# A change to a kernel

A Trainium2 kernel in Tile for eight cores. Each change is traced through the code before it is run; then its result is given, and at the end why.

## The inputs

From the reference program:

~~~python
D_MODEL = 1024
BATCH = 1
SEQ = 256
DEPTH = 1
HEAD_DIM = 64
A_HEADS = 8
B_HEADS = 8
N_SELF_HEADS = A_HEADS + B_HEADS
W_A = A_HEADS * HEAD_DIM
W_B = B_HEADS * HEAD_DIM
MOBA_BLOCK = 256
MOBA_TOPK = 3
MOBA_Q_CHUNK = 64
Q_BLOCK = 128
DSA_KV_RANK = 256
IDX_HEADS = 8
IDX_DIM = 32
DSA_TOPK = 256
REL_BUCKETS = 32
REL_MAX_DIST = 128
X_HEADS = 4
W_X = X_HEADS * HEAD_DIM
MEM_LEN = 256
N_GROUPS = 4
EXPERTS_PER_GROUP = 8
N_EXPERTS = N_GROUPS * EXPERTS_PER_GROUP
EXPERT_TOPK = 2
D_EXPERT = 512
MOE_BLOCK = 256
EPS = 1e-6
NEG = -1e30
OFF_AQ = 0
OFF_AK = OFF_AQ + W_A
OFF_AV = OFF_AK + W_A
OFF_BQ = OFF_AV + W_A
OFF_CKV = OFF_BQ + W_B
OFF_IQ = OFF_CKV + DSA_KV_RANK
OFF_IK = OFF_IQ + IDX_HEADS * IDX_DIM
OFF_IW = OFF_IK + IDX_DIM
OFF_GA = OFF_IW + IDX_HEADS
OFF_GB = OFF_GA + D_MODEL
IN_COLS = OFF_GB + D_MODEL
kernel_name = 'hybrid_moba_dsa_hmoe_block'
~~~

The reference program's inputs, by name, type and shape, before any split over the cores:

~~~text
x: bfloat16 [1, 256, 1024]
mem: bfloat16 [1, 256, 1024]
rel_bias: bfloat16 [32, 16]
final_norm: bfloat16 [1024]
norm_mix: bfloat16 [1, 1024]
w_in: bfloat16 [1, 1024, 4648]
ckv_norm: bfloat16 [1, 256]
w_uk: bfloat16 [1, 256, 512]
w_uv: bfloat16 [1, 256, 512]
w_oa: bfloat16 [1, 512, 1024]
w_ob: bfloat16 [1, 512, 1024]
w_out: bfloat16 [1, 1024, 1024]
norm_x: bfloat16 [1, 1024]
mem_norm: bfloat16 [1, 1024]
wq_x: bfloat16 [1, 1024, 256]
wk_x: bfloat16 [1, 1024, 256]
wv_x: bfloat16 [1, 1024, 256]
wo_x: bfloat16 [1, 256, 1024]
norm_moe: bfloat16 [1, 1024]
w_group: bfloat16 [1, 1024, 4]
b_group: bfloat16 [1, 4]
w_router: bfloat16 [1, 1024, 32]
b_router: bfloat16 [1, 32]
w1: bfloat16 [1, 32, 1024, 512]
w3: bfloat16 [1, 32, 1024, 512]
w2: bfloat16 [1, 32, 512, 1024]
~~~

## The kernel

This version passes the check below. Parts that the changes do not touch are left out, as marked.

~~~python
import math
import numpy as np
import ml_dtypes
from concourse import mybir
import concourse.bass as bass
DBG = None
EPS = 1e-6
BF = mybir.dt.bfloat16
F32 = mybir.dt.float32
OP = mybir.AluOpType
ACTF = mybir.ActivationFunctionType
AX = mybir.AxisListType.X
NEG = -1e30
def input_shard_spec():
    e = (None, ("core_a", "core_b", "hbm"), None, None)
    return {"w1": e, "w3": e, "w2": e, "mem": (None, ("core_a", "core_b", "hbm"), None)}
def _t5(dist):
    n = np.maximum(dist, 0)
    nf = np.maximum(n, 1).astype(np.float32)
    large = 16 + (np.log(nf / np.float32(16)) / math.log(8) * 16).astype(np.int32)
    return np.where(n < 16, n, np.minimum(large, 31))
def _consts():
# ... lines 23 to 34 left out
    f["BM2"] = bm2
    f["M32"] = (np.arange(128)[:, None] % 32 == np.arange(128)[None, :] % 32).astype(np.float32)
    f["iota32p"] = np.tile(np.arange(1, 33, dtype=np.float32), (128, 1))
    f["iota32"] = np.tile(np.arange(32, dtype=np.float32), (128, 1))
# ... lines 39 to 48 left out
    for j in range(512):
        if d[j] >= 0:
            oh[int(bk[j]), j] = 1
        else:
            oh[32, j] = NEG
    def pack(dct, dt):
        off, o = {}, 0
        for k, v in dct.items():
            off[k] = (o, v.shape[1])
            o += v.shape[1]
        return np.concatenate(list(dct.values()), 1).astype(dt), off
    return pack(f, np.float32), pack(b, ml_dtypes.bfloat16), oh.astype(ml_dtypes.bfloat16)
def kernel(tc, ins, outs):
    nc = tc.nc
# ... lines 63 to 67 left out
    tt = np.arange(256)
    cm_np = np.where(tt[None, :] <= tt[:, None], 0.0, NEG).astype(np.float32)
    cm_d = nc.inline_tensor(cm_np, name="cm")
    RG = [list(range(8))]
    def dbg(n, ap):
        if DBG is not None:
            DBG(n, ap)
    with tc.sbuf_pool(name="sb", bufs=1) as pool, tc.psum_pool(name="ps", bufs=8) as pp, tc.tile_pool(
        name="dr", bufs=1, space=bass.MemoryType.DRAM
    ) as dp:
        def T(shape, dt, name, tag=None, bufs=1):
            if tag is None:
                return pool.tile(shape, dt, name=name)
            return pool.tile(shape, dt, name=name, tag=tag, bufs=bufs)
        def PS(n, dt=F32):
            p = pp.tile([128, 512], F32, name=n, tag="b", bufs=8)
            return p if dt is F32 else p.bitcast(dt)
        def mm(out, lhsT, rhs, start, stop, tp=None):
            t_.matmul(out, lhsT, rhs, start=start, stop=stop, tile_position=tp, skip_group_check=True)
        r_ck = T([128, 8, 128], BF, "r_ck")
        r_k = T([128, 8, 32], F32, "r_k")
# ... lines 89 to 98 left out
        r_P2 = T([128, 2, 1024], BF, "r_P2")
        s.preload_act_table_set("natural_log_exp_and_others")
        chain = []
        def ld(dst, src, cap=768):
# ... lines 103 to 108 left out
            if i >= 0:
                tc.add_manual_dep(
# ... lines 111 to 116 left out
        def wv(k, *idx):
            w = ins[k][0]
            for a in idx:
                w = w[a]
            return w.rearrange("(c p) f -> p c f", p=128)
        pid = nc.sync.partition_id()
        pidv = nc.vector.partition_id()
# ... lines 124 to 153 left out
        CM = T([32, 256], F32, "CM")
# ... lines 155 to 158 left out
        ld(x[:], ins["x"][0].rearrange("(a q) f -> q a f", q=128), 9999)
        wck = T([128, 8, 256], BF, "wck", "wck", 1)
        ld(wck[:], win[:, :, 2048:2304], 9999)
        for a in range(2):
            nc.sync.dma_start(out=CM[a * 16 : a * 16 + 16, :], in_=cm_d[bass.ds(pid * 16 + a * 128, 16), :])
# ... lines 164 to 169 left out
        def cfx(k):
            o, n = cfo[k]
            return cf[:, o : o + n]
        def cbx(k):
            o, n = cbo[k]
            return cb[:, o : o + n]
        ident, identb = cfx("ident"), cbx("identb")
        ms_cm = tc.manual_schedule()
# ... lines 178 to 183 left out
        with cc_cm as cc, ms_cm:
            sem = list(cc.sems)
            def xchg(i, dst, src, sizes=None, **kw):
                dst = dst[:]
                inc = cc.remote_dma_broadcast_einops(dst, src, remote_sem=sem[i], sizes=sizes, **kw)
                cc.wait_inc(sem[i], inc, acquire=[dst])
            def warm(n):
                pw_ = PS("pwarm")
                for _ in range(n):
                    mm(pw_[:], onesb[:], onesb[:].unsqueeze(1).to_broadcast([128, 4, 128]), True, True)
            def rsq(out, in_, scale=1.0):
                n = out.shape[0]
                s.activation(out, in_, ACTF.Ln, bias=c_eps[0:n, 0:1], scale=scale)
                s.activation(out, out, ACTF.Exp, scale=-0.5)
            def sigm(out, z):
                s.activation(z, z, ACTF.Exp, scale=-1.0)
                s.activation(z, z, ACTF.Ln, bias=c_eps[:, 1:2])
                s.activation(out, z, ACTF.Exp, scale=-1.0)
            def bc(ap, shape, d):
                return ap.unsqueeze(d).to_broadcast(shape)
            pg = PS("pg", BF)
            t_.transpose(pg[:, 0:8], gr0[:], identb[0:8, 0:8])
# ... lines 206 to 224 left out
            gd = dp.tile([128, 2, 384], BF, name="gd")
            pus = []
            for j in range(2):
                pu = PS("pu")
                mm(pu[:, 0:384], relc[:, j, :], OHt[:, 0:384], True, True)
                pus.append(pu)
            prbo = PS("prbo")
            mm(prbo[:, 0:32], rso[:].to_broadcast([32, 128]), ident[0:32, 0:32], True, True)
            rBo = T([128, 32], F32, "rBo")
            s.copy(rBo[:], prbo[:, 0:32])
# ... lines 235 to 247 left out
            def tok(ap):
                return ap.rearrange("p (a r q) -> p a r q", a=2, r=8)
            xs = T([128, 8, 2, 256], BF, "xs", "xs", 1)
            pxs = []
            def x_tr(b2):
                px = PS("px", BF)
                for b in range(2):
                    for a in range(2):
                        t_.transpose(
                            px[:, b * 256 + a * 128 : b * 256 + a * 128 + 128],
                            x[:, a, (b2 * 2 + b) * 128 : (b2 * 2 + b) * 128 + 128],
                            identb,
                        )
                pxs.append(px)
            def x_hi(B):
                s.mul(xs[:, B, 0, :], pxs[B // 2][:, B % 2 * 256 : B % 2 * 256 + 256], gT0[:, B : B + 1])
            def x_lo(B):
                pv = pxs[B // 2][:, B % 2 * 256 : B % 2 * 256 + 256]
                v.scalar_tensor_tensor(xs[:, B, 1, :], pv, gT0[:, B : B + 1], xs[:, B, 0, :], OP.mult, OP.subtract)
            def x_lop(B):
                pv = pxs[B // 2][:, B % 2 * 256 : B % 2 * 256 + 256]
                xf = T([128, 256], F32, f"xf{B}", "t1", 8)
                s.mul(xf[:], pv, gT0[:, B : B + 1])
                g.tensor_tensor(xs[:, B, 1, :], xf[:], xs[:, B, 0, :], OP.subtract)
            pq = PS("pq")
# ... lines 273 to 295 left out
            for h in range(4):
                for c in range(2):
                    o = (h + c) % 4 * 32
                    mm(pS[c][o : o + 32, 0:256], qi[h * 32 : h * 32 + 32, c, :], kv_[h * 32 : h * 32 + 32], True, True, (h * 32, o))
            v.tensor_scalar(rr[:, 0, :], pS[0][:, 0:256], 0.0, wc[:, 0:1], OP.max, OP.mult)
            v.tensor_scalar(rr[:, 1, :], pS[1][:, 0:256], 0.0, wc[:, 1:2], OP.max, OP.mult)
# ... lines 302 to 314 left out
            for c in range(2):
                for i in range(16):
                    b, hl = i // 2, i % 2
                    mm(pc[:, c * 32 : c * 32 + 32], wck[:, b, c * 128 : c * 128 + 128], xso[:, b, hl, :], i == 0, i == 15)
            for B in range(4, 8):
                x_hi(B)
# ... lines 321 to 379 left out
            wq = T([128, 8, 296], BF, "wq", "wi")[:, :, 0:256]
            wox = T([128, 2, 1024], BF, "wox", "wck")
            for i in range(2):
                ld(wq[:, i * 4 : i * 4 + 4], wv("wq_x")[:, i * 4 : i * 4 + 4])
# ... lines 384 to 390 left out
            for b in range(8):
                mm(pqq[0:64, 0:256], wh[:, b, 0:64], xs[:, b, 0, :], b == 0, b == 7, (0, 0))
                mm(pqq[64:128, 0:256], wh[:, b, 192:256], xs[:, b, 0, :], b == 0, False, (0, 64))
            for b in range(8):
                mm(pkk[0:64, 0:256], wh[:, b, 64:128], xs[:, b, 0, :], b == 0, b == 7, (0, 0))
# ... lines 396 to 400 left out
            k = T([128, 256], F32, "k")
            s.mul(qf[0:64, :], pqq[0:64, 0:256], 0.125)
            s.copy(kf[0:64, :], pkk[0:64, 0:256])
            g.tensor_tensor(tok(qa[:]), tok(qf[0:64, :]), rB[0:64], OP.mult)
# ... lines 405 to 413 left out
            def gate_mm(j, lo=0, hi=16):
                if lo == 0:
                    pgas[j] = PS("pga")
                for i in range(lo, hi):
                    b, hl = i % 8, i // 8
                    mm(pgas[j][:, 0:256], wg[:, j, b, :], xs[:, b, hl, :], i == 0, i == 15)
            def gate_z(j):
                z = T([128, 256], F32, f"z{j}", "t1", 8)
                v.tensor_tensor(tok(z[:]), tok(pgas[j][:, 0:256]), rB, OP.mult)
                v.tensor_scalar(z[:], z[:], -44.0, None, OP.max)
                zs.append(z)
            def gate_act(j):
                sigm(gg[:, j], zs[j][:])
# ... lines 427 to 436 left out
            for a in range(2):
                mm(prs[:, a : a + 1], rrow[:, a * 128 : a * 128 + 128], ones[0:1, 0:1], True, True)
            rstd = T([128, 2], F32, "rstd")
            s.copy(rstd[:], prs[:, 0:2])
            for a in range(2):
                s.mul(vA[:, a, :], pva[:, a * 64 : a * 64 + 64], rstd[:, a : a + 1])
            for b in range(8):
                mm(pqq[64:128, 0:256], wh[:, b, 192:256], xs[:, b, 1, :], False, b == 7, (0, 64))
            v.tensor_tensor(tok(q[64:128, :]), tok(pqq[64:128, 0:256]), rB[64:128], OP.mult)
            ckv4 = r_ck[:].rearrange("p r (c l a q) -> p c l a r q", c=2, l=2, a=2)
            for i in range(4):
                c, hl = i // 2, i % 2
                mm(pkk[64:128, 0:256], wu[:, c, 0:64], ckv4[:, c, hl], i == 0, i == 3, (0, 64))
            s.mul(k[64:128, :], pkk[64:128, 0:256], 0.125)
            xchg(4, r_M, mk[:], **AP16)
            s_O = T([128, 2, 256], BF, "s_O")
            pls = {}
            for a in (1, 0):
                n = 128 * (a + 1)
                pl = pls[0, a] = PS("pl")
                mm(pl[:, 0:n], identb, toe[:, 0, a, 0:n], True, False)
                mm(pl[:, 0:n], qa[:, a * 128 : a * 128 + 128], ka[:, 0:n], False, True)
            for a in (1, 0):
                n = 128 * (a + 1)
                pl = pls[1, a] = PS("pl")
                mm(pl[:, 0:n], identb, toe[:, 1, a, 0:n], True, False)
                mm(pl[:, 0:n], q[64:128, a * 128 : a * 128 + 128], k[64:128, 0:n], False, False)
            Ps = {}
            def sm_max(j, a):
                n = 128 * (a + 1)
                pl = pls[j, a]
                nm = T([128, 1], F32, f"nm{j}{a}")
                v.tensor_reduce(nm[:], pl[:, 0:n], AX, OP.max, negate=True)
                P = T([128, 256], BF if j == 0 else F32, f"P{j}{a}", "P", 2)
                sm = T([128, 1], F32, f"sm{j}{a}")
                s.activation(P[:, 0:n], pl[:, 0:n], ACTF.Exp, bias=nm[:], accum_out=sm[:])
                Ps[j, a] = (P, sm)
            def sm_norm(j, a):
                P, sm = Ps[j, a]
                n = 128 * (a + 1)
                v.reciprocal(sm[:], sm[:])
                v.tensor_scalar(P[:, 0:n], P[:, 0:n], sm[:], None, OP.mult)
            PTs = {}
            def sm_tr(j, a):
                dt = BF if j == 0 else F32
                P, _ = Ps[j, a]
                if j not in PTs:
                    PTs[j] = T([128, 2, 256], dt, f"PT{j}", "t2", 4)
                pt = PS("pt", dt)
                n = 128 * (a + 1)
                for b in range(a + 1):
                    t_.transpose(pt[:, b * 128 : b * 128 + 128], P[:, b * 128 : b * 128 + 128], identb if j == 0 else ident)
                (s.copy if j == 0 else v.tensor_copy)(
                    PTs[j][:, 0 : a + 1, a * 128 : a * 128 + 128], pt[:, 0:n].rearrange("p (b t) -> p b t", b=a + 1)
                )
            def pv_out(j):
                sl = slice(64 * j, 64 * j + 64)
                vv = vA if j == 0 else vB
                po = PS("po")
                mm(po[sl, 0:256], vv[:, 0, :], PTs[j][:, 0, :], True, False, (0, 64 * j))
                mm(po[sl, 128:256], vv[:, 1, :], PTs[j][:, 1, 128:256], False, True, (0, 64 * j))
                s.copy(s_O[sl, 0], po[sl, 0:256])
                if j == 1:
                    v.tensor_tensor(s_O[sl, 1], po[sl, 0:256], s_O[sl, 0], OP.subtract)
                    src, dst = s_O[sl].rearrange("p l t -> p (l t)"), r_O[sl].rearrange("p r l t -> p r (l t)")
                else:
                    src, dst = s_O[sl, 0], r_O[sl, :, 0]
                xchg((1, 5)[j], dst, src, repeat="R p f -> S p R f")
# ... lines 505 to 510 left out
            for a in (1, 0):
                n = 128 * (a + 1)
                mm(pls[1, a][:, 0:n], identb, r_M[:, a, 0:n], False, True)
            gate_mm(0, 8, 16)
            sm_norm(0, 1)
# ... lines 516 to 548 left out
            def mem_v():
                pvt = PS("pvt", BF)
                for l in range(2):
                    for c in range(2):
                        t_.transpose(pvt[0:32, (l * 2 + c) * 128 : (l * 2 + c) * 128 + 128], vhl[:, l, c, :], identb)
                s_vm = T([32, 512], BF, "s_vm")
                s.copy(s_vm[:], pvt[0:32, 0:512])
                xchg(3, r_vm, s_vm[:], **AP16)
            def moe_w(k, e, tag=None, load=True):
                shape = [128, 8, 512] if k != "w2" else [128, 4, 1024]
                w = T(shape, BF, f"{k}_{e}", tag)
                for c in range(8 if load else 0):
                    if k == "w2":
                        c, n = c // 2, slice(c % 2 * 512, c % 2 * 512 + 512)
                    else:
                        n = slice(0, 512)
                    ld(w[:, c, n], wv(k, e)[:, c, n], 832)
                return w
            W1, W3, W2 = [None] * 4, [None] * 4, [None] * 4
            W1[0], W3[0] = moe_w("w1", 0), moe_w("w3", 0)
            W1[1], W3[1] = moe_w("w1", 1), moe_w("w3", 1)
            W2[0] = moe_w("w2", 0, "xs")
            W2[1] = moe_w("w2", 1, "wkv")
            W1[2], W3[2] = moe_w("w1", 2), moe_w("w3", 2)
            pkm = PS("pkm")
            mm(pkm[:, 128:160], rmo[:].to_broadcast([32, 128]), ident[0:32, 0:32], True, True)
            rmB = T([128, 32], F32, "rmB")
            s.copy(rmB[:], pkm[:, 128:160])
            psA, psB = PS("psA"), PS("psB")
            for h in range(8):
                mm(psA[:, 0:256], WOc[0:64, h, :], r_O[0:64, h, 0, :], h == 0, h == 7)
            for i in range(16):
                h, hl = i % 8, i // 8
                mm(psB[:, 0:256], WOc[64:128, h, :], r_O[64:128, h, hl, :], i == 0, i == 15)
            m = T([128, 256], F32, "m", "t1", 8)
            mB = T([128, 256], F32, "mB", "t1", 8)
            s_m = T([128, 8, 2, 2, 16], BF, "s_m")
            v.tensor_tensor(m[:], psA[:, 0:256], gg[:, 0], OP.mult)
            v.tensor_tensor(mB[:], psB[:, 0:256], gg[:, 1], OP.mult)
            v.tensor_tensor(m[:], m[:], mB[:], OP.add)
            mv = m[:].rearrange("p (a s q) -> p a s q", a=2, s=8)
            hi = s_m[:, :, 0].rearrange("p s a q -> p a s q")
            s.copy(hi, mv)
            v.tensor_tensor(s_m[:, :, 1].rearrange("p s a q -> p a s q"), mv, hi, OP.subtract)
            xchg(14, r_m, s_m[:].rearrange("p s l a q -> p s (l a q)"), rearrange="R p S f -> S p R f")
            for c in range(4):
                for i in range(16):
                    b, hl = i // 2, i % 2
                    mm(pkm[:, c * 32 : c * 32 + 32], wkv[:, b, c * 128 : c * 128 + 128], mos[:, b, hl, :], i == 0, i == 15)
            s_kv = T([128, 4, 32], F32, "s_kv")
            v.tensor_tensor(s_kv[:], pkm[:, 0:128].rearrange("p (c t) -> p c t", c=4), bc(rmB[:], [128, 4, 32], 1), OP.mult)
            xchg(2, r_km, s_kv[:, 0:2].rearrange("p c t -> p (c t)"), repeat="R p f -> S p R f")
            vhl = T([128, 2, 2, 32], BF, "vhl")
            g.tensor_copy(vhl[:, 0], s_kv[:, 2:4])
            g.tensor_tensor(vhl[:, 1], s_kv[:, 2:4], vhl[:, 0], OP.subtract)
            W1[3] = moe_w("w1", 3, "WO0")
            def resid(w, src, nk, prev, out, go, nm, div):
                xg = T([128, 8, 32], F32, "xg" + nm, "t1", 8)
                xgs = T([128, 8, 2, 32], BF, "xgs" + nm, "xgs", 1)
                sq = T([128, 8, 32], F32, "sq" + nm, "t1", 8)
                pr = PS("pr")
                for hf in range(2):
                    H = slice(hf * 4, hf * 4 + 4)
                    p1 = PS("p1")
                    for nb in range(4):
                        n = (hf * 4 + nb) * 128
                        for i in range(2 * nk):
                            kb, hl = i // 2, i % 2
                            mm(p1[:, nb * 32 : nb * 32 + 32], w[kb // 4][:, kb % 4, n : n + 128], src[:, kb, hl * 32 : hl * 32 + 32], i == 0, i == 2 * nk - 1)
                    v.tensor_tensor(out[:, H], p1[:, 0:128].rearrange("p (b t) -> p b t", b=4), prev[:, H], OP.add)
                    s.activation(sq[:, H], out[:, H], ACTF.Square, scale=1.0 / 32)
                    v.tensor_tensor(xg[:, H], out[:, H], bc(gT[:, go + hf * 4 : go + hf * 4 + 4], [128, 4, 32], 2), OP.mult)
                    v.tensor_copy(xgs[:, H, 0, :], xg[:, H])
                    v.tensor_tensor(xgs[:, H, 1, :], xg[:, H], xgs[:, H, 0, :], OP.subtract)
                    sr = T([128, 32], F32, "sr" + nm)
                v.tensor_reduce(sr[:], sq[:].rearrange("p b t -> p t b"), AX, OP.add)
                mm(pr[:, 0:32], ones[:], sr[:], True, True)
                rb = T([128, 32], F32, "rb" + nm)
                rsq(rb[:], pr[:, 0:32])
                return xg, xgs, sr, rb
            x1 = T([128, 8, 32], F32, "x1")
            _, xgs, _, rb1 = resid(wot, r_m, 8, xoT, x1, 8, "1", None)
            W3[3] = moe_w("w3", 3, "wout0")
            W2[2] = moe_w("w2", 2, "WO1", False)
            W2[3] = moe_w("w2", 3, "wout1", False)
            for nh in range(2):
                for e in (2, 3):
                    for c in range(4):
                        H = slice(nh * 512, nh * 512 + 512)
                        ld(W2[e][:, c, H], wv("w2", e)[:, c, H], 832)
            dbg("x1", x1[:])
            mem_v()
            pqx = PS("pqx")
            for c in range(2):
                for i in range(16):
                    b, hl = i // 2, i % 2
                    mm(pqx[:, c * 32 : c * 32 + 32], wq[:, b, c * 128 : c * 128 + 128], xgs[:, b, hl, :], i == 0, i == 15)
            qx = T([128, 2, 32], F32, "qx")
            v.tensor_tensor(qx[:], pqx[:, 0:64].rearrange("p (c t) -> p c t", c=2), bc(rb1[:], [128, 2, 32], 1), OP.mult)
            QX = T([128, 2, 2, 32], F32, "QX")
            v.tensor_tensor(
                QX[:], bc(qx[:], [128, 2, 2, 32], 2), cfx("BM2").unsqueeze(1).unsqueeze(3).to_broadcast([128, 2, 2, 32]), OP.mult
            )
            plx = PS("plx")
            kmv = r_km[:].rearrange("p r (c a q) -> p c a r q", c=2, a=2)
            for c in range(2):
                mm(plx[c * 64 : c * 64 + 64, 0:256], QX[:, c].rearrange("p h t -> p (h t)"), kmv[:, c], True, True, (0, c * 64))
            nmx = T([128, 1], F32, "nmx")
            v.tensor_reduce(nmx[:], plx[:, 0:256], AX, OP.max, negate=True)
            PX = T([128, 256], BF, "PX")
            smx = T([128, 1], F32, "smx")
            s.activation(PX[:], plx[:, 0:256], ACTF.Exp, bias=nmx[:], accum_out=smx[:])
            v.reciprocal(smx[:], smx[:])
            v.tensor_scalar(PX[:], PX[:], smx[:], None, OP.mult)
            ptx = PS("ptx", BF)
            PXT = T([128, 2, 128], BF, "PXT")
            for a in range(2):
                t_.transpose(ptx[:, a * 128 : a * 128 + 128], PX[:, a * 128 : a * 128 + 128], identb)
            v.tensor_copy(PXT[:], ptx[:, 0:256].rearrange("p (a q) -> p a q", a=2))
            pxo2 = PS("pxo2")
            for h in range(4):
                o = pxo2[(h % 2) * 64 : (h % 2) * 64 + 64, (h // 2) * 32 : (h // 2) * 32 + 32]
                for i in range(4):
                    a, hl = i // 2, i % 2
                    mm(o, r_vm[:, a, hl * 256 + h * 64 : hl * 256 + h * 64 + 64], PXT[:, a, h * 32 : h * 32 + 32], i == 0, i == 3, (0, (h % 2) * 64))
            xos = T([128, 2, 2, 32], BF, "xos")
            pv2 = pxo2[:, 0:64].rearrange("p (c t) -> p c t", c=2)
            v.tensor_copy(xos[:, :, 0, :], pv2)
            v.tensor_tensor(xos[:, :, 1, :], pv2, xos[:, :, 0, :], OP.subtract)
            x2 = T([128, 8, 32], F32, "x2", "xoT", 1)
            xg2, hgs, sq2, rb2 = resid([wox], xos[:].rearrange("p c l t -> p c (l t)"), 2, x1, x2, 24, "2", None)
            dbg("x2", x2[:])
            hb = T([128, 8, 32], BF, "hb")
            v.tensor_tensor(hb[:], xg2[:], bc(rb2[:], [128, 8, 32], 1), OP.mult)
            plr = PS("plr")
            for i in range(16):
                b, hl = i // 2, i % 2
                mm(plr[0:32, 0:36], hgs[:, b, hl, :], wr[:, b, :], i == 0, i == 15)
            mm(plr[0:32, 40:41], sq2[:], ones[:, 0:1], True, True)
            ph = PS("ph", BF)
            for b in range(8):
                t_.transpose(ph[0:32, b * 128 : b * 128 + 128], hb[:, b, :], identb)
            rc2 = T([32, 1], F32, "rc2")
            rsq(rc2[:], plr[0:32, 40:41])
            v.scalar_tensor_tensor(lg[:, 0:4], plr[0:32, 0:4], rc2[:], rbias[:, 0:4], OP.mult, OP.add)
            le = T([32, 32], F32, "le")
            v.scalar_tensor_tensor(le[:], plr[0:32, 4:36], rc2[:], rbias[:, 4:36], OP.mult, OP.add)
            g8 = T([32, 8], F32, "g8")
            i8 = T([32, 8], mybir.dt.uint32, "i8")
            v.max(g8[:], lg[:])
            v.max_index(i8[:], g8[:], lg[:])
            ng = T([32, 1], F32, "ng")
            v.tensor_scalar(ng[:], g8[:, 0:1], -1.0, None, OP.mult)
            ge = T([32, 8], F32, "ge")
            gs = T([32, 1], F32, "gs")
            s.activation(ge[:, 0:4], lg[:, 0:4], ACTF.Exp, bias=ng[:], accum_out=gs[:])
            s_H = T([32, 1024], BF, "s_H")
            s.copy(s_H[:, 0:512], ph[0:32, 0:512])
            gif = T([32, 1], F32, "gif")
            v.tensor_copy(gif[:], i8[:, 0:1])
            oh = T([32, 4], F32, "oh")
            v.tensor_scalar(oh[:], cfx("iota32")[0:32, 0:4], gif[:], -1e30, OP.not_equal, OP.mult)
            lev = le[:].rearrange("p (g e) -> p g e", g=4)
            v.tensor_tensor(lev, lev, bc(oh[:], [32, 4, 8], 2), OP.add)
            e8 = T([32, 8], F32, "e8")
            j8 = T([32, 8], mybir.dt.uint32, "j8")
            v.max(e8[:], le[:])
            v.max_index(j8[:], e8[:], le[:])
            ne = T([32, 1], F32, "ne")
            v.tensor_scalar(ne[:], e8[:, 0:1], -1.0, None, OP.mult)
            ee = T([32, 2], F32, "ee")
            es_ = T([32, 1], F32, "es_")
            s.activation(ee[:], e8[:, 0:2], ACTF.Exp, bias=ne[:], accum_out=es_[:])
            s.copy(s_H[:, 512:1024], ph[0:32, 512:1024])
            xchg(6, r_H, s_H[:], **AP16)
            jf = T([32, 2], F32, "jf")
            v.tensor_copy(jf[:], j8[:, 0:2])
            v.tensor_tensor(es_[:], es_[:], gs[:], OP.mult)
            v.reciprocal(es_[:], es_[:])
            v.tensor_scalar(ee[:], ee[:], es_[:], None, OP.mult)
            gt = T([32, 2, 32], F32, "gt")
            for j in range(2):
                v.tensor_scalar(gt[:, j, :], cfx("iota32")[0:32, :], jf[:, j : j + 1], ee[:, j : j + 1], OP.is_equal, OP.mult)
            s_G = T([32, 32], F32, "s_G")
            v.tensor_tensor(s_G[:], gt[:, 0], gt[:, 1], OP.add)
            xchg(7, r_G, s_G[:], **AP16)
            px2 = PS("px2")
            for b in range(8):
                c = b // 2
                mm(px2[c * 32 : c * 32 + 32, b % 2 * 128 : b % 2 * 128 + 128], x2[:, b, :], ident, True, True, (0, c * 32))
            x2q = T([128, 256], F32, "x2q")
            s.copy(x2q[:], px2[:, 0:256])
            g4 = r_G[:, :, bass.ds(pidv * 4, 4)]
            indb = T([128, 2, 4], BF, "indb")
            v.tensor_scalar(indb[:], g4, 0.0, None, OP.is_gt)
            warm(14)
            ppos = PS("ppos")
            mm(ppos[:, 0:8], cbx("U"), indb[:].rearrange("p a e -> p (a e)"), True, False)
            mm(ppos[:, 4:8], onesb[:], indb[:, 0, :], False, True)
            pos1 = T([128, 8], F32, "pos1")
            v.scalar_tensor_tensor(pos1[:], ppos[:, 0:8], 1.0, indb[:].rearrange("p a e -> p (a e)"), OP.add, OP.mult)
            warm(2)
            s_P = T([128, 2, 1024], BF, "s_P", "wh", 1)
            cms = []
            def rounds():
                inda = T([128, 2, 32], BF, "inda")
                v.tensor_scalar(inda[:], r_G[:], 0.0, None, OP.is_gt)
                pcn = PS("pcn")
                mm(pcn[0:1, 0:64], onesb[:, 0:1], inda[:].rearrange("p a e -> p (a e)"), True, True)
                cnt = T([1, 64], F32, "cnt")
                v.tensor_copy(cnt[:], pcn[0:1, 0:64])
                v.tensor_tensor(cnt[:, 0:32], cnt[:, 0:32], cnt[:, 32:64], OP.add)
                cmx = T([1, 1], F32, "cmx")
                v.tensor_reduce(cmx[:], cnt[:, 0:32], AX, OP.max)
                cmi = T([1, 1], mybir.dt.int32, "cmi")
                v.tensor_copy(cmi[:], cmx[:])
                cms.append(cmi)
            gws = []
            sg = T([128, 512], F32, "sg", "t2", 4)
            def moe_round(first):
                Sel = T([128, 8, 32], BF, "Sel", "Sel")
                v.tensor_tensor(Sel[:], bc(cfx("iota32p"), [128, 8, 32], 1), bc(pos1[:], [128, 8, 32], 2), OP.is_equal)
                if first:
                    gw = T([128, 8], F32, "gw")
                    v.tensor_copy(gw[:].rearrange("p (a e) -> p a e", a=2), g4)
                    gws.append(gw)
                SelW = T([128, 8, 32], BF, "SelW", "SelW")
                g.tensor_tensor(SelW[:], Sel[:], bc(gws[0][:], [128, 8, 32], 2), OP.mult)
                XT = T([128, 8, 128], BF, "XT", "x", 1)
                for b2 in range(2):
                    pX = PS("pX")
                    for b in range(4):
                        for a in range(2):
                            mm(
                                pX[:, b * 128 : b * 128 + 128],
                                r_H[:, a, (b2 * 4 + b) * 128 : (b2 * 4 + b) * 128 + 128],
                                Sel[:, a * 4 : a * 4 + 4, :].rearrange("p e k -> p (e k)"),
                                a == 0,
                                a == 1,
                            )
                    eng = s.copy if b2 % 2 else v.tensor_copy
                    eng(XT[:, b2 * 4 : b2 * 4 + 4, :], pX[:].rearrange("p (b k) -> p b k", b=4))
                pG = PS("pG", BF)
                for a in range(2):
                    t_.transpose(pG[:, a * 128 : a * 128 + 128], SelW[:, a * 4 : a * 4 + 4, :].rearrange("p e k -> p (e k)"), identb)
                if first:
                    rounds()
                Gt = T([128, 256], BF, "Gt", "Gt")
                s.copy(Gt[:], pG[:, 0:256])
                pys = [PS("py0"), PS("py1")]
                act = T([128, 512], BF, "act", "act")
                actT = T([128, 4, 128], BF, "actT", "actT")
                Y = T([128, 1024], BF, "Y", "wck", 1)
                def ffn1(h, W):
                    pz = PS("pz")
                    for b in range(8):
                        for e in range(4):
                            mm(pz[e * 32 : e * 32 + 32, 0:256], XT[:, b, e * 32 : e * 32 + 32], W[e][:, b, h * 256 : h * 256 + 256], b == 0, b == 7, (0, e * 32))
                    return pz
                def gate(h, pz1, pz3):
                    H = slice(h * 256, h * 256 + 256)
                    s.activation(sg[:, H], pz1[:, 0:256], ACTF.Silu)
                    v.tensor_tensor(act[:, H], sg[:, H], pz3[:, 0:256], OP.mult)
                def act_tr(h):
                    pA = PS("pA", BF)
                    for fb in range(2):
                        t_.transpose(pA[:, fb * 128 : fb * 128 + 128], act[:, (h * 2 + fb) * 128 : (h * 2 + fb) * 128 + 128], identb)
                    v.tensor_copy(actT[:, h * 2 : h * 2 + 2, :], pA[:, 0:256].rearrange("p (f k) -> p f k", f=2))
                def ffn2(nh, fbs):
                    for fb in fbs:
                        for e in range(4):
                            mm(pys[nh][e * 32 : e * 32 + 32, :], actT[:, fb, e * 32 : e * 32 + 32], W2[e][:, fb, nh * 512 : nh * 512 + 512], fb == 0, fb == 3, (0, e * 32))
                def y_out(nh):
                    for q in range(2):
                        n = nh * 512 + q * 256
                        (s.copy if q else v.tensor_copy)(Y[:, n : n + 256], pys[nh][:, q * 256 : q * 256 + 256])
                def combine(nh):
                    H = slice(nh * 512, nh * 512 + 512)
                    pos_ = [PS("pout"), PS("pout")]
                    for a in range(2):
                        mm(pos_[a][:], Gt[:, a * 128 : a * 128 + 128], Y[:, H], True, True)
                    for a in range(2):
                        if first:
                            (s.copy if a else v.tensor_copy)(s_P[:, a, H], pos_[a][:])
                        else:
                            v.tensor_tensor(s_P2[:, a, H], s_P2[:, a, H], pos_[a][:], OP.add)
                    if first:
                        inc = 0
                        for a in range(2):
                            inc += cc.remote_dma_broadcast_einops(r_P[:, a, H], s_P[:, a, H], remote_sem=sem[8 + 3 * nh], rearrange="R (S p) f -> S (R p) f")
                        cc.wait_inc(sem[8 + 3 * nh], inc, acquire=[r_P[:, :, H]])
                z = [ffn1(0, W1), ffn1(0, W3)]
                gate(0, *z)
                z = [ffn1(1, W1), ffn1(1, W3)]
                gate(1, *z)
                act_tr(0)
                ffn2(0, (0, 1))
                act_tr(1)
                ffn2(0, (2, 3))
                y_out(0)
                ffn2(1, (0, 1, 2))
                combine(0)
                ffn2(1, (3,))
                y_out(1)
                combine(1)
            s.preload_act_table_set("silu_and_others")
            moe_round(True)
            nmax = nc.values_load(cms[0][0:1, 0:1], min_val=0, max_val=256)
            s_P2 = T([128, 2, 1024], BF, "s_P2", "wg", 1)
            def tail(ss):
                s.preload_act_table_set("natural_log_exp_and_others")
                x3 = T([128, 256], F32, "x3")
                sq3 = T([128, 256], F32, "sq3", "t1", 8)
                s_F = T([128, 129], F32, "s_F")
                s_Fb, r_Fb = s_F.bitcast(BF), r_F.bitcast(BF)
                for hf in range(2):
                    p3 = PS("p3")
                    sl = slice(hf * 64, hf * 64 + 64)
                    for a in range(2):
                        for c in (hf * 2, hf * 2 + 1):
                            mm(p3[c * 32 : c * 32 + 32, 0:256], cbx("Es")[:, a * 32 : a * 32 + 32], r_P[:, a, c * 256 : c * 256 + 256], a == 0, a == 1, (0, c * 32))
                    v.tensor_tensor(x3[sl], p3[sl, 0:256], x2q[sl], OP.add)
                    s.activation(sq3[sl], x3[sl], ACTF.Square, scale=1.0 / 32, accum_out=s_F[sl, 128:129])
                    v.tensor_tensor(s_Fb[sl, 0:256], x3[sl], fnB[sl], OP.mult)
                    inc = 0
                    for c in (hf * 2, hf * 2 + 1):
                        inc += cc.remote_dma_broadcast_einops(
                            r_F[:, :, c, :], s_F[c * 32 : c * 32 + 32, :], remote_sem=sem[ss[hf]], **AP16
                        )
                    cc.wait_inc(sem[ss[hf]], inc, acquire=[r_F[:, :, hf * 2 : hf * 2 + 2, :]])
                rs3 = T([128, 2], F32, "rs3")
                v.tensor_reduce(rs3[:], r_F[:, :, :, 128], AX, OP.add)
                rsq(rs3[:], rs3[:])
                ov = outs[0][0].rearrange("(a q) f -> q a f", q=128)
                oF = T([128, 2, 4, 256], BF, "oF", "wg", 1)
                for hf in range(2):
                    H = slice(hf * 2, hf * 2 + 2)
                    v.tensor_scalar(oF[:, 0, H], r_Fb[:, 0, H, 0:256], rs3[:, 0:1], None, OP.mult)
                    s.mul(oF[:, 1, H], r_Fb[:, 1, H, 0:256], rs3[:, 1:2])
                    for a in range(2):
                        (s if a and hf else nc.sync).dma_start(
                            out=ov[:, a, hf * 512 : hf * 512 + 512], in_=oF[:, a, H].rearrange("p c f -> p (c f)")
                        )
            with tc.If(nmax > 32, preferred_fallthrough_block=False) as more:
                v.memset(s_P2[:], 0.0)
                with tc.For_i(32, nmax, 32):
                    v.tensor_scalar(pos1[:], pos1[:], -32.0, None, OP.add)
                    moe_round(False)
                inc = 0
                for a in range(2):
                    inc += cc.remote_dma_broadcast_einops(r_P2[:, a, :], s_P2[:, a, :], remote_sem=sem[16], rearrange="R (S p) f -> S (R p) f")
                cc.wait_inc(sem[16], inc, acquire=[r_P2[:]])
                p4 = PS("p4")
                for c in range(4):
                    for a in range(2):
                        mm(p4[c * 32 : c * 32 + 32, 0:256], cbx("Es")[:, a * 32 : a * 32 + 32], r_P2[:, a, c * 256 : c * 256 + 256], a == 0, a == 1, (0, c * 32))
                v.tensor_tensor(x2q[:], x2q[:], p4[:, 0:256], OP.add)
                tail((17, 18))
            with more.Else():
                tail((10, 12))
~~~

## The check

Each version is built for the chip and then run in the instruction-level simulator with its race detector on. The run must end, and the outputs must be finite and agree with the reference within bounds. A version can fail by a data race, a semaphore race, a deadlock, NaN or inf, wrong values, a read of memory that it has not written, or a refusal by the build. The simulator fills memory that was never written with NaN and refuses most reads of bytes that still belong to an earlier tile. Tile gives a tile its slot at its first write; tiles of one tag take their slots in the order in which the code first writes them, while other ready work may be reordered; a deadlock over slots is found when the kernel is built.

## Change 1, to the kernel above

~~~diff
--- before.py
+++ after.py
@@ -841,22 +841,23 @@
                 gate(0, *z)
                 z = [ffn1(1, W1), ffn1(1, W3)]
                 gate(1, *z)
-                act_tr(0)
-                ffn2(0, (0, 1))
-                act_tr(1)
-                ffn2(0, (2, 3))
-                y_out(0)
-                ffn2(1, (0, 1, 2))
-                combine(0)
-                ffn2(1, (3,))
-                y_out(1)
-                combine(1)
+                def second():
+                    act_tr(0)
+                    ffn2(0, (0, 1))
+                    act_tr(1)
+                    ffn2(0, (2, 3))
+                    y_out(0)
+                    ffn2(1, (0, 1, 2))
+                    combine(0)
+                    ffn2(1, (3,))
+                    y_out(1)
+                    combine(1)
+                return second
             s.preload_act_table_set("silu_and_others")
-            moe_round(True)
+            second = moe_round(True)
             nmax = nc.values_load(cms[0][0:1, 0:1], min_val=0, max_val=256)
             s_P2 = T([128, 2, 1024], BF, "s_P2", "wg", 1)
             def tail(ss):
-                s.preload_act_table_set("natural_log_exp_and_others")
                 x3 = T([128, 256], F32, "x3")
                 sq3 = T([128, 256], F32, "sq3", "t1", 8)
                 s_F = T([128, 129], F32, "s_F")
@@ -884,16 +885,21 @@
                 for hf in range(2):
                     H = slice(hf * 2, hf * 2 + 2)
                     v.tensor_scalar(oF[:, 0, H], r_Fb[:, 0, H, 0:256], rs3[:, 0:1], None, OP.mult)
-                    s.mul(oF[:, 1, H], r_Fb[:, 1, H, 0:256], rs3[:, 1:2])
+                    if hf:
+                        v.tensor_scalar(oF[:, 1, H], r_Fb[:, 1, H, 0:256], rs3[:, 1:2], None, OP.mult)
+                    else:
+                        s.mul(oF[:, 1, H], r_Fb[:, 1, H, 0:256], rs3[:, 1:2])
                     for a in range(2):
                         (s if a and hf else nc.sync).dma_start(
                             out=ov[:, a, hf * 512 : hf * 512 + 512], in_=oF[:, a, H].rearrange("p c f -> p (c f)")
                         )
             with tc.If(nmax > 32, preferred_fallthrough_block=False) as more:
+                second()
                 v.memset(s_P2[:], 0.0)
                 with tc.For_i(32, nmax, 32):
                     v.tensor_scalar(pos1[:], pos1[:], -32.0, None, OP.add)
-                    moe_round(False)
+                    moe_round(False)()
+                s.preload_act_table_set("natural_log_exp_and_others")
                 inc = 0
                 for a in range(2):
                     inc += cc.remote_dma_broadcast_einops(r_P2[:, a, :], s_P2[:, a, :], remote_sem=sem[16], rearrange="R (S p) f -> S (R p) f")
@@ -905,4 +911,6 @@
                 v.tensor_tensor(x2q[:], x2q[:], p4[:, 0:256], OP.add)
                 tail((17, 18))
             with more.Else():
+                s.preload_act_table_set("natural_log_exp_and_others")
+                second()
                 tail((10, 12))
~~~

### Trace

1. Hunks in order.
 - Hunk 1 (in `moe_round`): the tail of the round, `act_tr(0)` through `combine(1)`, becomes a closure `second`, which is returned. It touches `act`, `actT`, `Gt`, `Y` (tag "wck"), `pys`, `s_P`, `W2`, PSUM tiles `pA` and `pout`, and `sem[8]`, `sem[11]`.
 - Hunk 1, continued: `second = moe_round(True)` keeps the closure, and the table preload leaves `tail`.
 - Hunk 2: for `hf == 1`, `oF[:, 1, H]` moves from ScalarE to VectorE.
 - Hunk 3: the `If` block calls `second()` first, the loop calls `moe_round(False)()`, and a preload follows the loop.
 - Hunk 4: `Else` gets the preload and its own `second()`.

2. Names in the closure. `second` captures `first`, `act`, `actT`, `Gt`, `Y`, `pys` and the helpers of its own call. The saved closure has `first=True`, so `combine` writes `s_P` and sends to `r_P`. Inside the loop `moe_round(False)()` runs a fresh closure with `first=False`, which adds into `s_P2`. Python name `s_P2` is bound before any call with `first=False`. The loop's call happens inside the iteration, after its own gates. The name lookup holds.

3. Initialisation in the `If` block. `v.memset(s_P2[:], 0.0)` follows `second()`, and `s_P2` is touched only by `first=False` rounds, so the accumulator is zero before the first add. `pos1` is changed by -32 only in the loop; the saved `second()` does not read `pos1`, having `Gt` and `act` already. Values in the first round are therefore unchanged.

4. Tables. Does a function run with the wrong set? Between the `silu_and_others` preload and the new preload, `second()` uses `s.copy` only, and the Trainium skill's ScalarE page states that cheap functions such as copy appear in every set. The loop's `Silu` runs before the `If` preload. `rsq` in `tail` needs Ln and Exp and comes after a preload in each branch. Closed.

5. The `oF` move. `v.tensor_scalar(oF[:, 1, H], r_Fb[:, 1, H, 0:256], rs3[:, 1:2], None, OP.mult)` has the same form as the line above it: bf16 SBUF in, fp32 `[128,1]` scalar, bf16 out. The bytes `oF[:, 1, 2:4]` are written before the `a=1, hf=1` DMA, which is issued on `s`; the dependency from VectorE to that DMA is one that Tile tracks. Legal and ordered.

6. Which branch do the cores take? `cmx` is the maximum over all 32 experts of counts from the gathered `r_G`, so all eight cores see one `nmax`. No core sends in one branch while its peer waits in the other.

7. Tiles of the first round now have accessors in both branches. At build time the trace holds: the first round up to `gate(1)`, then the `If` body (`second()`, loop with a second `moe_round`, `tail`), then the `Else` body (`second()` again, `tail`). The tile objects in the saved closure are the same objects in both calls:
 - `Gt`#1: written by `s.copy(Gt[:], pG[:, 0:256])` before the `If`; read by `combine` in the `If` and again in the `Else`.
 - `act`#1: written by `gate`; read by `act_tr` in both.
 - `actT`#1, `Y`#1, `py0`#1, `py1`#1: first written in the `If`; written and read again in the `Else`.

8. How many slots do these tags have? `def T(shape, dt, name, tag=None, bufs=1)` passes `bufs=1` when a tag is given. `T([128, 256], BF, "Gt", "Gt")`, `T([128, 512], BF, "act", "act")`, `T([128, 4, 128], BF, "actT", "actT")` and `T([128, 1024], BF, "Y", "wck", 1)` each have one slot.

9. The loop body traced by hand, in the order it is built. `Sel`#2 needs `Sel`#1 gone: its last readers are `pX` matmuls and the `SelW` product, all before the `If`. `SelW`#1 ends with the transposes into `pG`. `XT`#1 ends with `ffn1`, before the `If`. These pass. Then `Gt`#2 is first written by `s.copy(Gt[:], pG[:, 0:256])`. The only slot of tag "Gt" belongs to `Gt`#1. A slot is released when all the accessors of its tile are done, and among the accessors of `Gt`#1 are the matmuls `mm(pos_[a][:], Gt[:, ...], Y[:, H], True, True)` of the `Else` copy. Those stand after the loop, in a block that directly follows its `If`, which is scheduled as one unit. So `Gt`#2 waits for a release that lies behind itself.

10. Could the mutual exclusion of the branches free the slot earlier? At run time only one branch executes, but the release is tied to the tile's accessors as traced, and no printed line ends `Gt`#1 inside the `If`. `act`#2, `actT`#2 and `Y`#2 meet the same obstacle after it. Before the change all these reads stood ahead of the `If`, so each #1 tile had ended before the loop's #2 was written; that is what the move removes.

11. PSUM count. Tag "b" has 8 slots. `py0`#1 and `py1`#1 would stay held across the loop, with two more for the loop's pair; four remain for `pX`, `pG`, `pcn`, `pz`, `pA` and `pout`. At `gate` only two `pz` are live, and in `combine` only two `pout`. Banks alone would not stop the build.

12. Semaphores. `second()` is emitted twice, each time with `remote_sem=sem[8 + 3 * nh]` and `cc.wait_inc(sem[8 + 3 * nh], ...)`, that is `sem[8]` and `sem[11]`. `tail`, the other piece emitted in both branches, is given separate pairs, `(17, 18)` and `(10, 12)`. If `wait_inc` counts up per call at build, the `Else` copy would wait for twice what arrives and would hang. How `cc` counts is not in the printed lines, so this remains a secondary doubt pointing the same way.

13. Weighing. Table sets, `oF`, values and branch agreement close. The single-slot tags do not: `Gt`#2 in the loop needs a slot whose holder is still read in the later `Else`, and this does not depend on the schedule or on the data. It should be met at build, ahead of any simulation, as a deadlock over slots; the semaphore doubt would come later. The one uncertainty is whether the builder ends a tile separately in each branch. The forecast is a deadlock.

Verdict before the run: it deadlocks (chance of passing: 17 in 100).

### Result

The version deadlocked.

~~~text
concourse.bass_interp.DeadlockException: Deadlock detected!
Tile pX_1713 (needed by I-1695, BassTileLoopBlock from kernel.py::899) is waiting for a slot of tag 'b' of pool 'ps' (bufs=8); only 2 of that tag's slots are held (by py0_1475, py1_1476), but this control-flow block can't start until as many are free as its body uses.
If the tiles on a line above must be live at the same time, raise bufs= for their tag or give some of them another tag.
Core 0, ins I-1935, InstLoadActFuncSet from kernel.py::902 deadlocked waiting for instruction I-1695, BassTileLoopBlock from kernel.py::899 to start in instruction I-1935
Core 0, ins I-1936, InstRemoteDMABroadcastHostgenTriggerAnt from kernel.py::905 deadlocked waiting for instruction I-1933, InstTensorTensor from kernel.py::834 to complete in instruction I-1936
Core 0, ins I-1936, InstRemoteDMABroadcastHostgenTriggerAnt from kernel.py::905 deadlocked waiting for instruction I-1921, InstTensorTensor from kernel.py::834 to complete in instruction I-1936
Core 0, ins I-1936, InstRemoteDMABroadcastHostgenTriggerAnt from kernel.py::905 deadlocked waiting for instruction I-1695, BassTileLoopBlock from kernel.py::899 to start in instruction I-1936
Core 0, ins I-1937, InstRemoteDMABroadcastHostgenTriggerAnt from kernel.py::905 deadlocked waiting for instruction I-1936, InstRemoteDMABroadcastHostgenTriggerAnt from kernel.py::905 to start in instruction I-1937
Core 0, ins I-1938, InstRemoteWaitInc from kernel.py::906 deadlocked waiting for instruction I-1937, InstRemoteDMABroadcastHostgenTriggerAnt from kernel.py::905 to complete in instruction I-1938
Core 0, ins I-1938, InstRemoteWaitInc from kernel.py::906 deadlocked waiting for instruction I-1936, I
~~~

## Trying a fix

The loop block (kernel.py::899) cannot start: `pX_1713` is its named tile of tag 'b', and `py0_1475` and `py1_1476` hold 2 of 8 slots. `pys` is made once in the first `moe_round`, but change 1 traces its `second()` in the `If` and again in `Else`. The later readers keep both tiles past the loop, whose block needs more than the six slots left. `Gt`, `act`, `actT` and `Y` have the same slip with one slot each. The printed message is cut. This repair ends what `second` first writes inside each arm: it makes `pys`, `actT`, `Y` and `s_P` anew per call. `Gt` and `act` are filled before the branch and must survive it, so later rounds take slots of tag "t1".

~~~diff
--- before.py
+++ after.py
@@ -749,5 +749,5 @@
             v.scalar_tensor_tensor(pos1[:], ppos[:, 0:8], 1.0, indb[:].rearrange("p a e -> p (a e)"), OP.add, OP.mult)
             warm(2)
-            s_P = T([128, 2, 1024], BF, "s_P", "wh", 1)
+            s_P = None
             cms = []
             def rounds():
@@ -794,10 +794,8 @@
                 if first:
                     rounds()
-                Gt = T([128, 256], BF, "Gt", "Gt")
+                Gt = T([128, 256], BF, "Gt", "Gt" if first else "t1", 1 if first else 8)
                 s.copy(Gt[:], pG[:, 0:256])
-                pys = [PS("py0"), PS("py1")]
-                act = T([128, 512], BF, "act", "act")
-                actT = T([128, 4, 128], BF, "actT", "actT")
-                Y = T([128, 1024], BF, "Y", "wck", 1)
+                pys = actT = Y = None
+                act = T([128, 512], BF, "act", "act" if first else "t1", 1 if first else 8)
                 def ffn1(h, W):
                     pz = PS("pz")
@@ -843,4 +841,10 @@
                 gate(1, *z)
                 def second():
+                    nonlocal pys, actT, Y, s_P
+                    pys = [PS("py0"), PS("py1")]
+                    actT = T([128, 4, 128], BF, "actT", "actT")
+                    Y = T([128, 1024], BF, "Y", "wck", 1)
+                    if first:
+                        s_P = T([128, 2, 1024], BF, "s_P", "wh", 1)
                     act_tr(0)
                     ffn2(0, (0, 1))
~~~

No PSUM tile crosses the branch any more, so all eight slots can be free for the loop. `Gt` and `act` of the first round keep their own slots; the loop's copies need 512 and 1024 bytes, and a "t1" slot has 1024, so no space is added. Remaining risks are an unprinted holder of "t1", and the exchange into `r_P` now announced in both arms on `sem[8]` and `sem[11]`, which is allowed. A pass is likely. Chance of passing: 80 in 100.

The patched version passed the check.

The run confirms that the patch cures the fault at build and in simulation, not run on a chip. Every hunk of change 1 stays. The hunks were not tested separately, so the single-slot obstacle of `Gt`, `act`, `actT` and `Y` is not proven. Making `s_P` anew was not needed for a slot: no printed tile of the loop takes tag "wh". That "t1" has free slots was a guess at unprinted lines, and held.

## Why change 1 failed

By the message, a control-flow block "can't start until as many are free as its body uses"; a tile with traced accessors in `Else` keeps its slot until after them, although only one arm executes. The loop body makes 15 `PS` calls on a tag of 8. Before the change the whole first round, `combine(1)` included, stood ahead of `tc.If`, so both tiles had ended.

On a chip. The build stops while the instructions are being ordered, so no program exists and nothing reaches a chip.

The trace in hindsight. The forecast was right, but the tag it blamed was not the reported one. Step 7 holds and decides it: tiles of the saved closure have accessors in `Else`, behind the loop. Step 11 is false where it says "Banks alone would not stop the build": it counts the tiles live at once, not what the block needs free. Its "four remain for `pX`, `pG`, `pcn`" is also wrong, because `pcn` comes from `rounds()`, called only `if first`, never in the loop. Step 9 walks into the loop body tile by tile until `Gt`#2 waits; by the message the loop is held as a whole block and is never entered. Step 13 rests on `Gt`#2, which remains a likely second obstacle, as no run tested it alone. Step 1 numbers four hunks, but the printed diff has three: its hunks 2 and 3 are one. Step 3 is false where it says that `s_P2` is touched only by `first=False` rounds: the `v.memset` and the sends into `r_P2` touch it too, though the accumulator is still zero before the first add. Step 12's doubt closes: each arm's dependents wait for that arm's own count, and the patched version still emits `second()` in both arms with the same `sem[8 + 3 * nh]`.

To carry over. When a closure emitted in both arms of an `If` captures tiles made outside it, check whether those tiles stay held across a loop inside the first arm, and compare the free slots of every tag, PSUM included, with what the whole loop block needs free before it can start, not with a hand count of the fewest tiles live at once.
